# A change to a kernel

A Trainium2 kernel in Tile for eight cores. Each change is traced through the code before it is run; then its result is given, and at the end why.

## The inputs

From the reference program:

~~~python
D_MODEL = 1024
BATCH = 1
SEQ = 512
DEPTH = 1
HEAD_DIM_A = 64
WIDTH_A = D_MODEL // 2
N_HEADS_A = WIDTH_A // HEAD_DIM_A
HEAD_DIM_B = 64
WIDTH_B = D_MODEL // 2
N_HEADS_B = WIDTH_B // HEAD_DIM_B
CONV_K = 5
CHUNK = 64
N_DIR = 2
N_GROUPS = 4
EXPERTS_PER_GROUP = 8
N_EXPERTS = N_GROUPS * EXPERTS_PER_GROUP
TOP_K = 2
D_EXPERT = D_MODEL // 4
N_MOD = 6
EPS = 1e-6
NEG_INF = -1e30
SPLIT_WIDTHS = (3 * WIDTH_A, WIDTH_A, 2 * N_DIR * N_HEADS_A,
                2 * WIDTH_B, WIDTH_B, WIDTH_B, 2 * N_DIR * N_HEADS_B, 2 * D_MODEL)
D_IN = sum(SPLIT_WIDTHS)
SPLIT_POINTS = tuple(sum(SPLIT_WIDTHS[: i + 1]) for i in range(len(SPLIT_WIDTHS) - 1))
kernel_name = "hybrid_gdn_mlstm_hiermoe_adaln"
~~~

## The kernel

This version passes the check below. Parts that the changes do not touch are left out, as marked.

~~~python
from concourse import mybir
import concourse.bass as bass
from concourse.kernels.custom_comms.mesh import tile_mesh_allgather_device, tile_mesh_alltoall_device
DEBUG = False
DBG_NAMES = []
BF = mybir.dt.bfloat16
F16 = mybir.dt.float16
F32 = mybir.dt.float32
I32 = mybir.dt.int32
ALU = mybir.AluOpType
ACTF = mybir.ActivationFunctionType
AX = mybir.AxisListType
# ... lines 13 to 19 left out
def kernel(tc, ins, outs):
    nc = tc.nc
    V, S, T, P, Q = nc.vector, nc.scalar, nc.tensor, nc.gpsimd, nc.sync
# ... lines 23 to 34 left out
    def bmid(ap, n):
        sh = list(ap.shape)
        return ap.unsqueeze(1).to_broadcast([sh[0], n] + sh[1:])
# ... lines 38 to 42 left out
    def LN(*a, **k):
        chained(lambda: S.activation(*a, func=ACTF.Ln, **k))
    def TANH(*a, **k):
        chained(lambda: S.activation(*a, func=ACTF.Tanh, **k))
    def LNEXP():
        chained(lambda: S.preload_act_table_set("natural_log_exp_and_others"))
    root = ExitStack()
    cp = root.enter_context(tc.sbuf_pool(name="const", bufs=1))
    psp = root.enter_context(tc.psum_pool(name="ps", bufs=8))
    def ps(dtype=F32, w=None):
        return psp.tile([128, w or (512 if dtype == F32 else 1024)], dtype, name="mm", tag="mm")
# ... lines 54 to 59 left out
    identh = cp.tile([128, 128], F16, name="identh")
# ... lines 61 to 67 left out
    mod2 = cp.tile([128, 4, 512], F16, name="mod2")
# ... lines 69 to 76 left out
    mg = cp.tile([128, 16, 64], F16, name="mg")
    orecv = cp.tile([128, 8, 64], F16, name="orecv")
    e1 = cp.tile([128, 1], F32, name="e1")
    pa_stack = ExitStack()
    pa = pa_stack.enter_context(tc.sbuf_pool(name="phA", bufs=1))
    x = pa.tile([128, 4, 1024], BF, name="x", tag="x")
    hnT = pa.tile([128, 8, 512], F16, name="hnT")
    wh = pa.tile([128, 8, 512], BF, name="wh")
    wm = pa.tile([128, 8, 256], BF, name="wm")
    aw1 = pa.tile([128, 8, 256], BF, name="aw1", tag="aw1")
    wgt = pa.tile([128, 8, 64], BF, name="wgt")
    cv = pa.tile([8, 128], BF, name="cv")
    cv2 = pa.tile([10, 128], BF, name="cv2")
    vcc = pa.tile([16, 128], BF, name="vcc")
    gn2 = pa.tile([128, 512], BF, name="gn2")
    abr = pa.tile([128, 256], BF, name="abr")
# ... lines 93 to 104 stand in the diff
    c1h = c1.__enter__()
    P.memset(identh[:], 0.0)
    P.affine_select(out=identh[:], in_=identh[:], compare_op=ALU.not_equal, fill=1.0, base=0,
                    pattern=[[-1, 128]], channel_multiplier=1)
    V.memset(vcc[:], 0.0)
# ... lines 110 to 117 stand in the diff
    P.iota(xi[:], pattern=[[1, 128]], base=0, channel_multiplier=0)
    gsi = pa.tile([2, 128], I32, name="gsi")
    P.iota(gsi[:], pattern=[[1, 128]], base=0, channel_multiplier=0)
    for j, nm in enumerate(["gdn_dt_bias", "mlstm_f_bias", "mlstm_i_bias", "gdn_a_log"]):
        Q.dma_start(cbx[:, j, :], ins[nm][0])
    Zf = pa.tile([128, 512], F32, name="Zf")
    Gc = pa.tile([36, 512], F32, name="Gc")
    selR = pa.tile([100, 4, 128], F32, name="selR")
    selC = pa.tile([100, 8], F32, name="selC")
    P.memset(wg4[:], 0.0)
    P.memset(Gc[:], 0.0)
    P.memset(Zf[:], 0.0)
    xps = []
    for ti in range(3):
# ... lines 132 to 134 left out
        xps.append(xp)
# ... lines 136 to 138 left out
        P.affine_select(out=selR[:, j, :], in_=selR[:, j, :], compare_op=ALU.not_equal, fill=val, base=-r,
                        pattern=[[0, 128]], channel_multiplier=1)
    def sel_c(r, c_, val):
        P.affine_select(out=selC[:], in_=selC[:], compare_op=ALU.not_equal, fill=val,
                        base=-(8 * r + c_), pattern=[[1, 8]], channel_multiplier=8)
# ... lines 144 to 155 left out
    P.affine_select(out=mf[:], in_=mf[:], compare_op=ALU.is_ge, fill=NEG, base=0,
                    pattern=[[1, 128]], channel_multiplier=-1)
    P.affine_select(out=mb[:], in_=mb[:], compare_op=ALU.is_ge, fill=NEG, base=0,
                    pattern=[[-1, 128]], channel_multiplier=1)
    P.memset(onesh[:], 1.0)
    P.memset(tri[:], 1.0)
    P.affine_select(out=tri[:], in_=tri[:], compare_op=ALU.is_ge, fill=0.0, base=0,
                    pattern=[[1, 128]], channel_multiplier=-1)
    P.memset(pairm[:], 0.0)
    for o_ in (-64, 0, 64):
        P.affine_select(out=pairm[:], in_=pairm[:], compare_op=ALU.not_equal, fill=1.0, base=o_,
                        pattern=[[-1, 128]], channel_multiplier=1)
    P.tensor_copy(identf[:], identh[:])
# ... lines 169 to 175 left out
    mfb = pa.tile([128, 128], BF, name="mfb")
    P.tensor_copy(mfb[:], mf[:])
    P.tensor_copy(mbb[:], mb[:])
    vb = pa.tile([128, 4, 65], F16, name="vb")
    P.memset(vb[:, :, 64:65], 1.0)
    Q.dma_start(wgt[:, :, 0:32], win[:, :, 2048:2080])
    Q.dma_start(wgt[:, :, 32:64], win[:, :, 4128:4160])
    Q.dma_start(vcc[0:5, :].rearrange("p (j c) -> p j c", j=2),
                gc.rearrange("f (j c) -> f j c", j=3)[:, 0:2, bass.ds(pq * 64, 64)])
    Q.dma_start(vcc[5:10, :].rearrange("p (j c) -> p j c", j=2),
                mc.rearrange("f (j c) -> f j c", j=2)[:, :, bass.ds(pq * 64, 64)])
    Q.dma_start(vcc[10:15, 0:64], gc[:, bass.ds(pq * 64 + 1024, 64)])
    for i, o in enumerate([0, 512]):
        Q.dma_start(wh[:, :, i * 64:(i + 1) * 64], win[:, :, bass.ds(pq * 64 + o, 64)])
    Q.dma_start(vcc[15:16, 0:64], ins["gdn_norm_g"][:, :])
    Q.dma_start(vcc[15:16, 64:128], ins["mlstm_norm_g"][:, bass.ds(pq * 64, 64)])
# ... lines 192 to 196 left out
    S.activation(cth[:], cT[:, 0:8], ACTF.Exp, scale=-1.0)
    V.tensor_scalar(cth[:], cth[:], 1.0, None, ALU.add)
# ... lines 199 to 215 left out
    V.tensor_scalar(rr_[:, 5:6], rr_[:, 4:5], -1.0, 1.0, ALU.mult, ALU.add)
# ... lines 217 to 219 left out
    V.tensor_tensor(sgn[:], rr_[:, 1:2], rr_[:, 2:3], ALU.add)
    V.tensor_scalar(sgn[:], sgn[:], -2.0, 1.0, ALU.mult, ALU.add)
# ... lines 222 to 237 left out
    scr = pa.tile([128, 1024], BF, name="scr", tag="sg", bufs=5)
    scr2 = pa.tile([128, 1024], BF, name="scr2", tag="sg", bufs=5)
    def stat(t):
        if t < 3:
            S.activation(scr[:], x[:, t, :], ACTF.Square, accum_out=ssq[:, t:t + 1])
        else:
            V.scalar_tensor_tensor(scr2[:], x[:, t, :], 1.0, x[:, t, :], ALU.mult, ALU.mult, accum_out=ssq[:, t:t + 1])
    def rstd(t):
        LN(rst[:, t:t + 2], ssq[:, t:t + 2], scale=1.0 / 1024, bias=e1[:])
        S.activation(rst[:, t:t + 2], rst[:, t:t + 2], ACTF.Exp, scale=-0.5)
# ... lines 248 to 252 left out
    lge = pa.tile([128, 8, 128], F16, name="lge", tag="da", bufs=2)
    lm = pa.tile([128, 7, 128], F16, name="lm")
# ... lines 255 to 257 left out
    T.transpose(vp1[:, 0:10], cv2[:], identb[0:10, 0:10])
# ... lines 259 to 264 left out
    for _ in range(7):
        T.matmul(warm[:], lhsT=identh[:], rhs=xf[:].bitcast(F16)[:, 0:256].unsqueeze(1).to_broadcast([128, 2, 256]), start=True, stop=True)
    modl = pa.tile([128, 2], F32, name="modl")
    V.tensor_tensor(modl[:], mp[:, 0:2], cT[:, 8:10], ALU.add)
    (rsem,) = c1h.sems
    n1 = c1h.remote_dma_broadcast_einops(mod1[:].rearrange("p (r j) -> p r j", j=2), modl[:], remote_sem=rsem, repeat="R p f -> S p R f")
# ... lines 271 to 298 left out
    for t in range(2, 4):
        V.tensor_scalar(dg[:, t, :], identh[:], rst[:, t:t + 1], None, ALU.mult)
    A1 = pa.tile([128, 8], F32, name="A1")
    V.scalar_tensor_tensor(A1[:], mod1[:, 8:16], 1.0, cT[:, 10:18], ALU.add, ALU.mult)
    wgv = wgt[:].rearrange("p k (a d j h) -> p k a d j h", a=2, d=2, j=2)
    wg4v = wg4[:].rearrange("p k (q r) -> p k q r", q=4)
    for (a_, j_, q0, r_) in [(0, 0, 0, 0), (0, 0, 0, 2), (1, 1, 0, 1), (1, 1, 0, 3), (1, 0, 2, 1), (0, 1, 2, 2)]:
        P.tensor_copy(wg4v[:, :, q0:q0 + 2, r_], wgv[:, :, a_, :, j_, bass.ds(pp_, 1)].squeeze(3))
    gp = ps()
    def gate_mm(k):
        T.matmul(gp[:, 0:512], lhsT=wg4[:, k, :], rhs=hnT[:, k, :], start=k == 0, stop=k == 7)
# ... lines 310 to 316 left out
    for k in range(8):
# ... lines 318 to 322 left out
        if k % 2 == 0:
            S.activation(hnT[:, k, :], tp[:, 0:512], ACTF.Identity, scale=A1[:, k:k + 1], bias=mod1[:, k:k + 1])
        else:
            V.tensor_scalar(hnT[:, k, :], tp[:, 0:512], A1[:, k:k + 1], mod1[:, k:k + 1], ALU.mult, ALU.add)
        if k == 2:
            vp2 = ps(BF)
            T.transpose(vp2[:, 0:16], vcc[:], identb[0:16, 0:16])
            S.copy(vecT[:, 38:54], vp2[:, 0:16])
# ... lines 331 to 335 left out
            S.copy(cbs[:], cbp[:, 0:32].rearrange("p (a h) -> p a h", a=4))
# ... lines 337 to 341 left out
    P.tensor_copy(cb4[:], cbs[:, :, bass.ds(pp_, 1)].squeeze(2))
    dW = pa.tile([128, 15, 128], BF, name="dW")
    def dws(ti):
        for i in range(5 * ti, 5 * ti + 5):
            P.tensor_scalar(dW[:, i, :], identb[:], vecT[:, 38 + i:39 + i], None, ALU.mult)
# ... lines 347 to 357 left out
    dbg("hnT", hnT[:])
# ... lines 359 to 362 left out
    V.tensor_reduce(sb[:], cbm[:], AX.X, ALU.add)
    S.activation(coef[:], cb4[:, 3:4], ACTF.Exp)
    V.tensor_tensor(coef[:], coef[:], mk[:, 0:1], ALU.mult)
    V.tensor_tensor(coef[:], rr_[:, 1:2], coef[:], ALU.subtract)
    feats = {}
    pcs = {}
    r4 = lambda ap: ap.rearrange("p (i f) -> p i f", i=4)
    def proj(ti):
        pj = ps()
        for k in range(8):
            T.matmul(pj[:], lhsT=wh[:, k, ti * 128:(ti + 1) * 128], rhs=hnT[:, k, :], start=k == 0, stop=k == 7)
        return pj
    def conv_mm(ti):
        pc = ps()
        for i in range(5):
            T.matmul(pc[:], lhsT=dW[:, ti * 5 + i, :], rhs=xps[ti][:, i:i + 512], start=i == 0, stop=i == 4)
        pcs[ti] = pc
    def tanh_half(src, name, p0=0, p1=128):
        sg_ = pa.tile([128, 512], F32, name=name, tag="sg", bufs=5)
        TANH(sg_[p0:p1], src[p0:p1], scale=0.5)
        return sg_
    sgs = {}
    def silu_a(ti):
        hp = 64 if ti == 2 else 128
        sgs[ti] = tanh_half(pcs[ti], f"sg{ti}", 0, hp)
    def silu_b(ti):
        hp = 64 if ti == 2 else 128
        ft = pa.tile([128, 512], F16, name=f"ft{ti}")
        feats[ti] = ft
        V.scalar_tensor_tensor(ft[0:hp, :], sgs[ti][0:hp, :], 1.0, pcs[ti][0:hp, :], ALU.add, ALU.mult)
# ... lines 393 to 398 left out
    def rowb(j):
        rp = ps()
        T.matmul(rp[:], lhsT=selR[0:(100 if j >= 2 else 36), j, :], rhs=(Zf[0:100, :] if j >= 2 else Gc[:]), start=True, stop=True)
        return rp
    cols = pa.tile([128, 4, 6], F32, name="cols")
    Dd = {j: pa.tile([128, 4, 128], F16, name=f"Dd{j}") for j in range(4)}
    Do = {j: pa.tile([128, 768], F16, name=f"Do{j}") for j in range(4)}
    das = {}
    def ddiag_a(j, rp):
        das[j] = da = pa.tile([128, 4, 128], F32, name=f"da{j}", tag="da", bufs=2)
        mm_ = (mf if j % 2 == 0 else mb)
        for i in range(4):
            V.scalar_tensor_tensor(da[:, i, :], rp[:, i * 128:(i + 1) * 128], cols[:, i, j:j + 1], mm_[:], ALU.add, ALU.add)
    def ddiag_b(j):
        S.activation(Dd[j][:], das[j][:], ACTF.Exp)
    def doff(j, rp, i):
        if j % 2 == 0 and i < 3:
            S.activation(Do[j][:, FO[i]:FO[i] + 384 - 128 * i], rp[:, 128 * (i + 1):512], ACTF.Exp, bias=cols[:, i, j:j + 1])
        if j % 2 == 1 and i > 0:
            S.activation(Do[j][:, BO[i]:BO[i] + 128 * i], rp[:, 0:128 * i], ACTF.Exp, bias=cols[:, i, j:j + 1])
    A2A = "R p S f -> S p R f"
    c2 = tc.collective(replica_groups=G8, shared_outs=[mod2[:], mg[:], orecv[:]], sems=3)
    c2h = c2.__enter__()
    pj0 = proj(0)
    ab = pa.tile([128, 512], F32, name="ab", tag="sg", bufs=5)
    z = pa.tile([128, 512], F32, name="z", tag="sg", bufs=5)
    sp = pa.tile([128, 512], F32, name="sp", tag="sp")
    S.activation(ab[:], gp[:], ACTF.Abs, scale=sgn[:], bias=sb[:])
    V.tensor_scalar(z[:], gp[:], sgn[:], sb[:], ALU.mult, ALU.add)
    S.activation(ab[:], ab[:], ACTF.Exp, scale=-1.0, bias=raw[:, 2:3])
    LN(ab[:], ab[:], bias=1.0)
    S.copy(xps[0][:, 2:514], pj0[:])
    S.preload_act_table_set("exp_and_others")
    V.tensor_tensor(lm[:], lge[:, 1:8, :], lge[:, 0:7, :], ALU.subtract)
    V.scalar_tensor_tensor(sp[:], z[:], raw[:, 1:2], ab[:], ALU.max, ALU.add)
    lg = pa.tile([36, 512], F32, name="lg")
    V.tensor_scalar(lg[:], sp[0:36, :], coef[0:36, :], None, ALU.mult)
# ... lines 436 to 438 left out
    LNEXP()
    S.copy(xps[1][:, 2:514], pj1[:])
    V.tensor_tensor_scan(Gc[0:4, :], lg[0:4, :], lg[0:4, :], 0.0, ALU.add, ALU.bypass)
    silu_b(0)
    sq = pa.tile([128, 512], BF, name="sq")
    V.tensor_tensor(sq[:], feats[0][:], feats[0][:], ALU.mult)
    V.tensor_tensor_scan(Gc[32:36, ::-1], lg[32:36, ::-1], lg[32:36, ::-1], 0.0, ALU.add, ALU.bypass)
    pj2 = ps()
    def pj2_u(k):
        T.matmul(pj2[:], lhsT=wh[:, k, 256:384], rhs=hnT[:, k, :], start=k == 0, stop=k == 7)
    sqp = ps()
    T.matmul(sqp[:], lhsT=blk[:], rhs=sq[:], start=True, stop=True)
    for k in range(4):
        pj2_u(k)
    def rmask(j, mk_):
        rm = ps()
        T.matmul(rm[:], lhsT=selR[0:36, j, :], rhs=Gc[:], start=True, stop=False)
# ... lines 456 to 463 stand in the diff
    S.preload_act_table_set("exp_and_others")
    cps = ps()
    for t in range(4):
        T.matmul(cps[:, t * 2:(t + 1) * 2], lhsT=Zf[0:36, t * 128:(t + 1) * 128], rhs=selC[0:36, 0:2], start=True, stop=True)
    qT = pa.tile([64, 512], F16, name="qT")
    kT = pa.tile([64, 512], F16, name="kT")
    V.tensor_tensor(kT[:], feats[0][64:128, :], rs[64:128, :], ALU.mult)
    V.tensor_copy(cols[:, :, 0:2], cps[:, 0:8].rearrange("p (a b) -> p a b", a=4))
# ... lines 472 to 485 stand in the diff
    Cms = {}
# ... lines 487 to 503 stand in the diff
        for i, f in enumerate(fns):
            last = i == len(fns) - 1
            task(name if last else f"{name}#{i}", "PE", cost, f, list(deps) if i == 0 else [f"{name}#{i - 1}"], bank=name if i == 0 else None, rel=rel)
    def ready(t):
        for d_ in t["deps"]:
            if d_ not in emitted:
                return False
            sl_, en_ = emitted[d_]
            if en_ != t["eng"] and sl_ >= st["slot"]:
                return False
        return True
    def pump(**budget):
        st["slot"] += 1
        for eng, bud in budget.items():
            used = 0.0
            again = True
            while again and used < bud:
                again = False
                for t in tasks:
                    if t["eng"] != eng or not ready(t) or (used and used + t["cost"] > bud + 0.05):
                        continue
                    if t["bank"] and len(live) >= MAXL:
                        continue
                    if t["bank"]:
                        live[t["bank"]] = set(t["rel"])
                    t["fn"]()
                    emitted[t["name"]] = (st["slot"], eng)
                    tasks.remove(t)
                    for b_ in list(live):
                        live[b_].discard(t["name"])
                        if not live[b_]:
                            del live[b_]
                    used += t["cost"]
                    again = True
                    break
    def flush():
        while tasks:
            n_ = len(tasks)
            pump(PE=1.0, ACT=.6, DVE=.6, POOL=1.2)
            pump(PE=1.0, ACT=.6, DVE=.6, POOL=1.2)
            assert len(tasks) < n_, [t["name"] for t in tasks]
    bk_ = {}
    def mmb(name, **kw):
        def fn():
            if name not in bk_:
                bk_[name] = ps()
            T.matmul(bk_[name][:], **kw)
        return fn
    Co = [pa.tile([128, 768], F16, name=f"Co{d}") for d in range(2)]
    va = pa.tile([128, 4, 64], F16, name="va")
    bk = pa.tile([64, 512], F16, name="bk")
    feats2 = pa.tile([128, 512], F16, name="ft2")
    feats[2] = feats2
    blkT = lambda t_, i: t_[:, i * 128:(i + 1) * 128]
    def strip(dst, src, i, d, Dsrc, sc=None, eng=None):
        o, w, lo = (FO[i], 384 - 128 * i, 128 * (i + 1)) if d == 0 else (BO[i], 128 * i, 0)
        if sc is None:
            (eng or V).tensor_tensor(dst[:, o:o + w], src[:, lo:lo + w], Dsrc[:, o:o + w], ALU.mult)
        else:
# ... lines 563 to 588 stand in the diff
        silu_a(1)
    task("sg1", "ACT", .48, sg1, ["conv1"])
    task("silu1", "DVE", .6, lambda: silu_b(1), ["sg1"])
    for i in (0, 3, 1, 2):
        ds_ = [d for d in range(2) if has(i, d)]
# ... lines 594 to 629 stand in the diff
            task(f"doff{j}_{i}", "ACT", .14 + .0009 * swid(i, j - 2), lambda i=i, j=j: doff(j, rps[j], i), [f"rps{j}", "cols2"])
    task("bk", "DVE", .2, lambda: V.tensor_copy(bk[:], feats[1][64:128, :]), ["silu1"])
    def qbd_f():
        bk_["qbd"] = q_ = ps()
        for i in range(4):
            T.matmul(blkT(q_, i), lhsT=blkT(bk, i), rhs=feats[1][0:64, i * 128:(i + 1) * 128], start=True, stop=True)
    task("qbd", "PE", .25, qbd_f, ["bk", "silu1"], "qbd", ["Pd2", "Pd3"])
    for j in (2, 3):
        task(f"Pd{j}", "DVE", .6, lambda j=j: V.scalar_tensor_tensor(Dd[j][:], r4(bk_["qbd"][:]), 1.0 / 32, Dd[j][:], ALU.mult, ALU.mult), ["qbd", f"Dd{j}"])
    for i in (0, 3, 1, 2):
        ds_ = [d for d in range(2) if has(i, d)]
        def qb_f(i=i):
            bk_[f"qb{i}"] = ps()
            T.matmul(bk_[f"qb{i}"][:], lhsT=blkT(bk, i), rhs=feats[1][0:64, :], start=True, stop=True)
        task(f"qb{i}", "PE", .22, qb_f, ["bk", "silu1"], f"qb{i}", [f"Po{2 + d}_{i}" for d in ds_])
        for d in ds_:
            task(f"Po{2 + d}_{i}", "DVE", .08 + .001 * swid(i, d), lambda i=i, d=d: strip(Do[2 + d], bk_[f"qb{i}"], i, d, Do[2 + d], 1.0 / 32), [f"qb{i}", f"doff{2 + d}_{i}"])
    mms("pz", [mmb("pz", lhsT=wh[:, k, 384:512], rhs=hnT[:, k, :], start=k == 0, stop=k == 7) for k in range(8)], .22, [], ["sgz", "GTa"])
    def sgz():
        sgs["z"] = tanh_half(bk_["pz"], "sgz")
    task("sgz", "ACT", .48, sgz, ["pz"])
    task("GTa", "DVE", .6, lambda: V.scalar_tensor_tensor(GT[0:64, :], sgs["z"][0:64, :], 1.0, bk_["pz"][0:64, :], ALU.add, ALU.mult), ["sgz"])
    task("GTb", "DVE", .34, lambda: V.tensor_scalar(GT[64:128, :], sgs["z"][64:128, :], 1.0, None, ALU.add), ["sgz"])
    em = pa.tile([128, 4, 2], F32, name="em")
    task("em", "ACT", .1, lambda: S.activation(em[:], cols[:, :, 4:6], ACTF.Exp), ["cols2"])
# ... lines 655 to 657 left out
    def pblk(j, i, jt):
        if i == jt:
            return Dd[j][:, i, :]
        o = foff(i, jt) if j % 2 == 0 else boff(i, jt)
        return Do[j][:, o:o + 128]
    def op_f(d):
        bk_[f"op{d}"] = q_ = ps()
        for j in range(4):
            lst = list(range(j + 1)) if d == 0 else list(range(j, 4))
            for n_, i in enumerate(lst):
                T.matmul(q_[:, j * 65:(j + 1) * 65], lhsT=pblk(2 + d, i, j), rhs=vb[:, i, :], start=n_ == 0, stop=n_ == len(lst) - 1)
    opv = lambda d: bk_[f"op{d}"][:, 0:260].rearrange("p (j f) -> p j f", j=4)
    for d in range(2):
        task(f"op{d}", "PE", .4, lambda d=d: op_f(d), ["vb", f"Pd{2 + d}"] + [f"Po{2 + d}_{i}" for i in range(4) if has(i, d)], f"op{d}", [f"hbm{d}"])
        task(f"abs{d}", "ACT", .05, lambda d=d: S.activation(dns[d][:], opv(d)[:, :, 64:65], ACTF.Abs), [f"op{d}"])
        task(f"max{d}", "DVE", .2, lambda d=d: V.tensor_tensor(dns[d][:], dns[d][:], em[:, :, d:d + 1], ALU.max), [f"abs{d}", "em"])
        task(f"rec{d}", "DVE", .2, lambda d=d: V.reciprocal(dns[d][:], dns[d][:]), [f"max{d}"])
        task(f"hbm{d}", "DVE", .34, lambda d=d: V.tensor_tensor((hb_ if d == 0 else hb2)[:], opv(d)[:, :, 0:64], dns[d][:].to_broadcast([128, 4, 64]), ALU.mult), [f"rec{d}"])
    mu = pa.tile([128, 4], F32, name="mu")
    sst = pa.tile([128, 8], F32, name="sst")
    task("hb1", "DVE", .4, lambda: V.tensor_tensor(hb_[:], hb_[:], hb2[:], ALU.add), ["hbm0", "hbm1"])
    task("hb2", "DVE", .4, lambda: V.tensor_reduce(mu[:], hb_[:], AX.X, ALU.add), ["hb1"])
    task("hb3", "DVE", .2, lambda: V.tensor_scalar(mu[:], mu[:], -1.0 / 64, None, ALU.mult), ["hb2"])
    task("hb4", "DVE", .4, lambda: V.tensor_tensor(hb_[:], hb_[:], bc(mu[:], 64), ALU.add), ["hb3"])
# ... lines 682 to 694 stand in the diff
        T.matmul(bk_["mod2"][h * 64:(h + 1) * 64, 0:256], lhsT=cact[:, k:k + 1].to_broadcast([128, 64]), rhs=aw2[:, k, h, :], start=k == 0, stop=k == 7)
    mms("mod2", [lambda h=h, k=k: mod2_mm(h, k) for h in range(2) for k in range(8)], .11, [], ["modl2"])
# ... lines 697 to 702 stand in the diff
            T.matmul(blkT(tp0, i), lhsT=UU[d][:, i, :], rhs=identh[:], start=True, stop=True)
        S.copy(TT[d][:], r4(tp0[:]))
    def level(lev):
        b = 1 << lev
        def sub(ap, par):
            return ap.rearrange("p (n two b) -> p n two b", two=2, b=b)[:, :, par, :]
        allsub = lambda ap, par: ap.rearrange("p i (n two b) -> p (i n) two b", two=2, b=b)[:, :, par, :]
        pview = lambda q_, lo: q_[:, lo:lo + 256].rearrange("p (m b) -> p m b", b=b)
        n_ = (lev - 1) * 2
        Vs = [(Vs_a[:, n_ + d, :] if lev < 3 else Vs_b[:, n_ - 4 + d, :]).rearrange("p (i f) -> p i f", i=4) for d in range(2)]
        vps, tps = {}, {}
        for d in (1, 0):
            vps[d] = ps()
            for i in range(4):
                T.matmul(vps[d][:, i * 64:(i + 1) * 64], lhsT=Cms[lev, d][:, i, :], rhs=sub(TT[d][:, i, :], d), start=True, stop=True)
            S.copy(allsub(Vs[d], d), pview(vps[d], 0))
        if lev < 6:
# ... lines 720 to 741 stand in the diff
    yy = [pa.tile([128, 4, 64], F16, name=f"yy{d}") for d in range(2)]
    def need(*names):
        while any(n_ not in emitted for n_ in names):
            want = set(names)
            grow = True
            while grow:
                grow = False
                for t in tasks:
                    if t["name"] in want:
                        for d_ in t["deps"]:
                            if d_ not in emitted and d_ not in want:
                                want.add(d_)
                                grow = True
            rest = [t for t in tasks if t["name"] not in want]
            keep = [t for t in tasks if t["name"] in want]
            tasks[:] = keep
            pump(PE=1.0, ACT=1.0, DVE=1.0, POOL=1.0)
            tasks.extend(rest)
    def sub_a(step, d):
        c_ = step if d == 0 else 3 - step
        if step > 0:
            ap_ = ps()
            prev = list(range(c_)) if d == 0 else list(range(3, c_, -1))
            T.matmul(ap_[:, 0:64], lhsT=identh[:], rhs=va[:, c_, :], start=True, stop=False)
            for n_, s_ in enumerate(prev):
                o = foff(s_, c_) if d == 0 else boff(s_, c_)
                T.matmul(ap_[:, 0:64], lhsT=Co[d][:, o:o + 128], rhs=yy[d][:, s_, :], start=False, stop=n_ == len(prev) - 1)
            r_ = pa.tile([128, 64], F16, name=f"r{d}", tag=f"r{d}", bufs=2)
            (V.tensor_copy if d == 0 else S.copy)(r_[:], ap_[:, 0:64])
            return r_[:]
        return va[:, c_, :]
    def sub_b(step, d, rhs):
        c_ = step if d == 0 else 3 - step
        yp = ps()
        T.matmul(yp[:, 0:64], lhsT=UU[d][:, c_, :], rhs=rhs, start=True, stop=True)
        (V.tensor_copy if d == 0 else S.copy)(yy[d][:, c_, :], yp[:, 0:64])
    need("va", *[f"Co{d}_{i}" for d in range(2) for i in range(4) if has(i, d)])
    MAXL = 5
# ... lines 780 to 789 stand in the diff
    need(*[f"P{x_}{d}_{i}" for d in range(2) for i in range(4) for x_ in "do" if x_ == "d" or has(i, d)])
    oa = ps()
    for j in range(4):
# ... lines 793 to 798 stand in the diff
    oav = r4(oa[:, 0:256])
    os_ = pa.tile([128, 4, 64], F32, name="os_")
    S.activation(os_[:], oav, ACTF.Square)
    V.tensor_reduce(sst[:, 4:8], os_[:], AX.X, ALU.add)
# ... lines 803 to 808 stand in the diff
    otp = ps(F16)
    for t in range(4):
        T.transpose(otp[:, t * 128:(t + 1) * 128], on[:, t, :], identh[:])
    osend = pa.tile([128, 512], F16, name="osend", tag="Cm1", bufs=3)
# ... lines 813 to 818 stand in the diff
    c2.__exit__(None, None, None)
    V.scalar_tensor_tensor(A2[:], mod2[:, 2, :], 1.0, gn2[:], ALU.add, ALU.mult)
    pa_stack.close()
    pb = root.enter_context(tc.sbuf_pool(name="phB", bufs=1, reuse_waits="tile"))
    wd = pb.tile([128, 4, 2, 1024], BF, name="wd")
    hall = pb.tile([128, 4, 1024], F16, name="hall")
    cm4 = pb.tile([128, 4, 4], F16, name="cm4")
    KP = [(0, 4), (4, 6), (6, 8)]
    yrecv = [pb.tile([128, 8, (b_ - a_) * 64], BF, name=f"yrecv{i}") for i, (a_, b_) in enumerate(KP)]
    fall = [pb.tile([128, 8, 256], BF, name=f"fall{i}") for i in range(2)]
    c3 = tc.collective(replica_groups=G8, shared_outs=[hall[:], cm4[:], yrecv[0][:], yrecv[1][:], yrecv[2][:], fall[0][:], fall[1][:]], sems=8)
    c3h = c3.__enter__()
    for e in range(4):
        Q.dma_start(wd[:, e], ins["w_down"][0][e].rearrange("(k p) f -> p k f", p=128))
# ... lines 833 to 841 left out
    for g in range(2):
# ... lines 843 to 850 left out
        V.tensor_tensor(yt[:, sl], yv[0], mg[:, 4 * g:4 * g + 4, :], ALU.mult)
        V.tensor_tensor(yt2[:, sl], yv[1], mg[:, 8 + 4 * g:12 + 4 * g, :], ALU.mult)
        V.tensor_tensor(yT[:, sl], yt[:, sl], yt2[:, sl], ALU.add)
# ... lines 854 to 856 left out
        for j in range(4):
            T.transpose(stp[:, j * 128:(j + 1) * 128], mod2[:, 1, j * 128:(j + 1) * 128], identh[:])
        for j in range(4):
            T.transpose(stp[:, 512 + j * 128:512 + (j + 1) * 128], mod2[:, 3, j * 128:(j + 1) * 128], identh[:])
        gt2 = pb.tile([128, 2, 4], F32, name="gt2")
        S.copy(gt2[:], stp[:, 512:1024].rearrange("p (j h i) -> p h j i", j=4, h=2)[:, :, :, 0])
        sh2T = pb.tile([128, 4, 2, 64], F16, name="sh2T")
        S.copy(sh2T[:], stp[:, 0:512].rearrange("p (j h i) -> p j h i", j=4, h=2))
# ... lines 865 to 876 left out
    S.copy(l0[:], l0p[0:64, 0:36])
    V.tensor_tensor(tmp[:], op2[:], mod2[:, 0, :], ALU.mult)
    V.tensor_tensor(hT[:], tmp[:], xo[:], ALU.add)
    dbg("hT", hT[:])
    def rms(src, i):
        S.activation(scq[:], src[:], ACTF.Square, accum_out=st2[:, i:i + 1])
        sp_ = ps()
        T.matmul(sp_[:, 0:1], lhsT=pairm[:], rhs=st2[:, i:i + 1], start=True, stop=True)
        LN(st2[:, i + 1:i + 2], sp_[:, 0:1], scale=1.0 / 1024, bias=e1[:])
        S.activation(st2[:, i + 1:i + 2], st2[:, i + 1:i + 2], ACTF.Exp, scale=-0.5)
# ... lines 887 to 890 left out
    for j in range(4):
        T.transpose(htp[:, j * 128:(j + 1) * 128], ht2[:, j * 128:(j + 1) * 128], identh[:])
# ... lines 893 to 897 left out
    V.scalar_tensor_tensor(hs[:], ht2[:], rr, mod2[:, 1, :], ALU.mult, ALU.add)
    dbg("hs", hs[:])
    for h in range(2):
        c3h.remote_dma_broadcast_einops(hall[:, :, h * 512:(h + 1) * 512], hs[h * 64:(h + 1) * 64, :], remote_sem=c3h.sems[0], repeat="R (a p) f -> S (R p) a f", sizes={"a": 4})
    lg_ = pb.tile([64, 36], F32, name="lg_")
    V.scalar_tensor_tensor(lg_[:], lp[0:64, 0:36], rr[0:64], l0[:], ALU.mult, ALU.add)
# ... lines 904 to 914 left out
    V.tensor_tensor(em_[:], lg_[:, 4:36].rearrange("p (g e) -> p g e", g=4), bc(ge[:], 8), ALU.add)
# ... lines 916 to 919 left out
    S.activation(gx[:], lg_[:, 0:4], ACTF.Exp, bias=gm[:, 1:2], accum_out=gm[:, 2:3])
    S.activation(ex[:], emf, ACTF.Exp, bias=gm[:, 3:4])
# ... lines 922 to 925 left out
    c3h.remote_dma_broadcast_einops(cm4[:], cmb[:].rearrange("p (s f) -> p s f", s=8), remote_sem=c3h.sems[1], rearrange="R (a p) S f -> S (R p) a f", sizes={"a": 4})
    c3h.wait_inc(c3h.sems[1], 16, acquire=[cm4[:]])
    c3h.wait_inc(c3h.sems[0], 32, acquire=[hall[:]])
    S.preload_act_table_set("silu_and_others")
# ... lines 930 to 947 left out
    def gather(OH):
        xg = pb.tile([128, 8, 4 * CAP], F16, name="xg", tag="xg")
        for k in range(8):
# ... lines 951 to 953 left out
            (S.copy if k % 2 else V.tensor_copy)(xg[:, k, :], xp_[:, 0:4 * CAP])
        return xg
    def slots(OH):
# ... lines 957 to 962 left out
        V.tensor_tensor(wsm[:], wsp[:, 0:4 * NB].rearrange("p (j e) -> p j e", j=NB), bmid(emask[:], NB), ALU.mult)
        V.tensor_reduce(ws[:], wsm[:], AX.X, ALU.add)
        OT = pb.tile([128, NB, 512], F16, name="OT", tag="OT")
        for j in range(NB):
            tp_ = ps(F16)
            for a in range(4):
                T.transpose(tp_[:, a * 128:(a + 1) * 128], ohb(OH, a)[:, j * 128:(j + 1) * 128], identh[:])
            (S.copy if j % 2 else V.tensor_copy)(OT[:, j, :].rearrange("p (s a q) -> p a s q", s=8, a=4), tp_[:, 0:512].rearrange("p (a s q) -> p a s q", a=4, s=8))
# ... lines 971 to 980 left out
            sg = pb.tile([128, 2 * CAP], F32, name="sgm", tag="sgm", bufs=2)
# ... lines 982 to 1060 left out
    for i, (ka, kb) in enumerate(KP):
# ... lines 1062 to 1065 left out
        c3h.remote_dma_broadcast_einops(yrecv[i][:], ysend[i][:].rearrange("p s k i -> p s (k i)"), remote_sem=c3h.sems[2 + i], rearrange=A2A)
# ... lines 1067 to 1069 left out
    for i, (ka, kb) in enumerate(KP):
        c3h.wait_inc(c3h.sems[2 + i], 16, acquire=[yrecv[i][:]])
# ... lines 1072 to 1078 left out
    for i in range(2):
        V.scalar_tensor_tensor(ob[i][:], yps[:, i * 256:(i + 1) * 256], rr2, gfr[:, i * 256:(i + 1) * 256], ALU.mult, ALU.mult)
        c3h.remote_dma_broadcast_einops(fall[i][:], ob[i][:], remote_sem=c3h.sems[5 + i], repeat="R p f -> S p R f")
    for i in range(2):
        c3h.wait_inc(c3h.sems[5 + i], 16, acquire=[fall[i][:]])
# ... lines 1084 to 1087 left out
~~~

## The check

Each version is built for the chip and then run in the instruction-level simulator with its race detector on. The run must end, and the outputs must be finite and agree with the reference within bounds. A version can fail by a data race, a semaphore race, a deadlock, NaN or inf, wrong values, a read of memory that it has not written, or a refusal by the build. The simulator fills memory that was never written with NaN and refuses most reads of bytes that still belong to an earlier tile. Tile gives a tile its slot at its first write; tiles of one tag take their slots in the order in which the code first writes them, while other ready work may be reordered; a deadlock over slots is found when the kernel is built.

## Change 1, to the kernel above

~~~diff
--- before.py
+++ after.py
@@ -93,12 +93,14 @@
     wg4 = pa.tile([128, 8, 128], BF, name="wg4", tag="wg4")
     cbx = pa.tile([2, 4, 8], BF, name="cbx")
     Q.dma_start(cv[:], ins["c"].rearrange("o (k p) -> (o k) p", p=128))
-    LNEXP()
     xv = ins["x"][0].rearrange("(t p) d -> p t d", p=128)
-    Q.dma_start(x[:, 0:2, :], xv[:, 0:2, :])
     pq = Q.partition_id()
     ps_ = S.partition_id()
+    S.dma_start(cv2[0:2, :], ins["ada_b"][0][bass.ds(ps_ * 256, 256)].rearrange("(k p) -> k p", p=128))
+    S.dma_start(cv2[2:10, :], ins["norm_mix_g"].rearrange("o (k p) -> (o k) p", p=128))
+    LNEXP()
     Q.dma_start(aw1[:], ins["ada_w"][0][:, bass.ds(pq * 256, 256)].rearrange("(k p) e -> p k e", p=128))
+    Q.dma_start(x[:, 0:2, :], xv[:, 0:2, :])
     Q.dma_start(x[:, 2:4, :], xv[:, 2:4, :])
     win = ins["w_in"][0].rearrange("(k p) e -> p k e", p=128)
     c1 = tc.collective(replica_groups=G8, shared_outs=[mod1[:]], sems=1)
@@ -110,8 +112,6 @@
     V.tensor_copy(identb[:], identh[:])
     gc = ins["gdn_conv_w"][0]
     mc = ins["mlstm_conv_w"][0]
-    S.dma_start(cv2[0:2, :], ins["ada_b"][0][bass.ds(ps_ * 256, 256)].rearrange("(k p) -> k p", p=128))
-    S.dma_start(cv2[2:10, :], ins["norm_mix_g"].rearrange("o (k p) -> (o k) p", p=128))
     pcol = pa.tile([128, 1], I32, name="pcol")
     P.iota(pcol[:], pattern=[[0, 1]], base=0, channel_multiplier=1)
     xi = pa.tile([128, 128], I32, name="xi")
@@ -456,8 +456,7 @@
         T.matmul(r4(rm[:]), lhsT=identb[:], rhs=bmid(mk_[:], 4), start=False, stop=True)
         return rm
     rm1 = rmask(1, mbb)
-    V.tensor_tensor(Zf[32:36, :], sp[96:100, :], Gc[32:36, :], ALU.add)
-    V.tensor_tensor(Zf[0:32, :], sp[64:96, :], Gc[0:32, :], ALU.add)
+    V.tensor_tensor(Zf[0:36, :], sp[64:100, :], Gc[0:36, :], ALU.add)
     rs = pa.tile([128, 512], F32, name="rs", tag="sg", bufs=5)
     LN(rs[:], sqp[:], bias=e4[:])
     S.activation(rs[:], rs[:], ACTF.Exp, scale=-0.5)
@@ -472,14 +471,13 @@
     kkd = ps()
     for i in range(4):
         T.matmul(kkd[:, i * 128:(i + 1) * 128], lhsT=kT[:, i * 128:(i + 1) * 128], rhs=kT[:, i * 128:(i + 1) * 128], start=True, stop=True)
-    rm0 = rmask(0, mfb)
     rps = {0: rowb(0)}
     for k in range(4, 8):
         pj2_u(k)
-    for d, rm in ((1, rm1), (0, rm0)):
-        for i in range(4):
-            S.activation(Dd[d][:, i, :], rm[:, i * 128:(i + 1) * 128], ACTF.Exp, bias=cols[:, i, d:d + 1])
-    V.tensor_tensor_scan(Zf[64:68, :], Zf[0:4, :], Zf[0:4, :], 0.0, ALU.max, ALU.bypass)
+    km0 = pa.tile([128, 4, 128], F16, name="km0")
+    V.tensor_tensor(km0[:], r4(kkd[:]), bmid(lm[:, 0, :], 4), ALU.mult)
+    for i in range(4):
+        S.activation(Dd[1][:, i, :], rm1[:, i * 128:(i + 1) * 128], ACTF.Exp, bias=cols[:, i, 1:2])
     Cd = [pa.tile([128, 4, 128], F16, name=f"Cd{d}") for d in range(2)]
     TT = [pa.tile([128, 4, 128], F16, name=f"TT{d}") for d in range(2)]
     UU = [pa.tile([128, 4, 128], F16, name=f"UU{d}") for d in range(2)]
@@ -487,17 +485,23 @@
     def cmask(lev, d, eng):
         Cms[lev, d] = pa.tile([128, 4, 128], F16, name=f"Cm{lev}{d}", tag=f"Cm{d}", bufs=3)
         eng.tensor_tensor(Cms[lev, d][:], Cd[d][:], bmid(lm[:, lev, :], 4), ALU.mult)
-    for d in (1, 0):
-        V.tensor_tensor(Cd[d][:], r4(kkd[:]), Dd[d][:], ALU.mult)
-        V.tensor_tensor(UU[d][:], Cd[d][:], bmid(lm[:, 0, :], 4), ALU.mult)
+    def uinit(d):
+        V.tensor_tensor(UU[d][:], km0[:], Dd[d][:], ALU.mult)
         V.tensor_tensor(UU[d][:], UU[d][:], bmid(identh[:], 4), ALU.add)
-        if d == 1:
-            cmask(1, 1, V)
-    for lev in (1, 2, 3):
+    uinit(1)
+    ddiag_a(0, rps[0])
+    ddiag_b(0)
+    V.tensor_tensor(Cd[1][:], r4(kkd[:]), Dd[1][:], ALU.mult)
+    cmask(1, 1, V)
+    uinit(0)
+    V.tensor_tensor(Cd[0][:], r4(kkd[:]), Dd[0][:], ALU.mult)
+    for lev in (1, 2):
         cmask(lev, 0, P)
+    P.tensor_tensor(qT[:], feats[0][0:64, :], rs[0:64, :], ALU.mult)
+    cmask(3, 0, P)
     tasks, emitted, live = [], {}, {}
     st = {"slot": 0}
-    MAXL = 4
+    MAXL = 3
     def task(name, eng, cost, fn, deps=(), bank=None, rel=()):
         tasks.append(dict(name=name, eng=eng, cost=cost, fn=fn, deps=list(deps), bank=bank, rel=rel))
     def mms(name, fns, cost, deps=(), rel=()):
@@ -563,26 +567,38 @@
             V.scalar_tensor_tensor(dst[:, o:o + w], src[:, lo:lo + w], sc, Dsrc[:, o:o + w], ALU.mult, ALU.mult)
     has = lambda i, d: (i < 3) if d == 0 else (i > 0)
     swid = lambda i, d: (384 - 128 * i) if d == 0 else 128 * i
-    for n_, j in enumerate(("doff0",)):
-        for i in range(3):
-            task(f"doff0_{i}", "ACT", .14 + .0009 * swid(i, 0), lambda i=i: doff(0, rps[0], i))
+    def rps_f(j):
+        rps[j] = rowb(j)
     live["rps0"] = {f"doff0_{i}" for i in range(3)}
+    for i in range(3):
+        task(f"doff0_{i}", "ACT", .14 + .0009 * swid(i, 0), lambda i=i: doff(0, rps[0], i))
     live["pj2"] = {"xps2"}
     task("xps2", "DVE", .6, lambda: V.tensor_copy(xps[2][:, 2:514], pj2[:]))
-    task("qT", "POOL", 1.1, lambda: P.tensor_tensor(qT[:], feats[0][0:64, :], rs[0:64, :], ALU.mult))
-    mms("conv2", [mmb("conv2", lhsT=dW[:, 10 + i, :], rhs=xps[2][:, i:i + 512], start=i == 0, stop=i == 4) for i in range(5)], .22, ["xps2"], ["sg2", "ftv", "silu2"])
+    mms("conv2", [mmb("conv2", lhsT=dW[:, 10 + i, :], rhs=xps[2][:, i:i + 512], start=i == 0, stop=i == 4) for i in range(5)], .22, ["xps2"], ["sg2", "silu2"])
     def sg2():
         pcs[2] = bk_["conv2"]
         silu_a(2)
     task("sg2", "ACT", .48, sg2, ["conv2"])
-    task("ftv", "ACT", .48, lambda: S.copy(feats2[64:128, :], pcs[2][64:128, :]), ["sg2"])
     task("silu2", "DVE", .6, lambda: V.scalar_tensor_tensor(feats2[0:64, :], sgs[2][0:64, :], 1.0, pcs[2][0:64, :], ALU.add, ALU.mult), ["sg2"])
     def rps1_f():
         rps[1] = rowb(1)
     task("rps1", "PE", 1.06, rps1_f, [], "rps1", [f"doff1_{i}" for i in (1, 2, 3)])
     for i in (1, 2, 3):
         task(f"doff1_{i}", "ACT", .14 + .0009 * swid(i, 1), lambda i=i: doff(1, rps[1], i), ["rps1"])
+    task("Mf", "DVE", 1.12, lambda: V.tensor_tensor_scan(Zf[64:68, :], Zf[0:4, :], Zf[0:4, :], 0.0, ALU.max, ALU.bypass))
     task("Mb", "DVE", 1.12, lambda: V.tensor_tensor_scan(Zf[96:100, ::-1], Zf[32:36, ::-1], Zf[32:36, ::-1], 0.0, ALU.max, ALU.bypass))
+    qks = {}
+    for i in range(4):
+        ds_ = [d for d in range(2) if has(i, d)]
+        def qev(i=i):
+            qks[i] = pa.tile([128, 512], F16, name=f"qk{i}", tag="qk", bufs=3)
+            S.copy(qks[i][:], bk_[f"qk{i}"][:])
+        mms(f"qk{i}", [mmb(f"qk{i}", lhsT=blkT(kT, i), rhs=qT[:], start=True, stop=True)], .22, [], [f"qe{i}"])
+        task(f"qe{i}", "ACT", .48, qev, [f"qk{i}"])
+        for d in range(2):
+            task(f"Pd{d}_{i}", "POOL", .38, lambda i=i, d=d: P.tensor_tensor(Dd[d][:, i, :], blkT(qks[i], i), Dd[d][:, i, :], ALU.mult), [f"qe{i}"])
+        for d in ds_:
+            task(f"Po{d}_{i}", "POOL", .1 + .002 * swid(i, d), lambda i=i, d=d: strip(Do[d], qks[i], i, d, Do[d], None, P), [f"qe{i}", f"Co{d}_{i}"])
     mms("conv1", [mmb("conv1", lhsT=dW[:, 5 + i, :], rhs=xps[1][:, i:i + 512], start=i == 0, stop=i == 4) for i in range(5)], .22, [], ["sg1", "silu1"])
     def sg1():
         pcs[1] = bk_["conv1"]
@@ -594,36 +610,25 @@
         mms(f"kk{i}", [mmb(f"kk{i}", lhsT=blkT(kT, i), rhs=kT[:], start=True, stop=True)], .22, [], [f"Co{d}_{i}" for d in ds_])
         for d in ds_:
             task(f"Co{d}_{i}", "DVE", .08 + .001 * swid(i, d), lambda i=i, d=d: strip(Co[d], bk_[f"kk{i}"], i, d, Do[d], -1.0), [f"kk{i}", f"doff{d}_{i}"])
-    def vtp_f():
-        bk_["vtp"] = v_ = ps(F16)
-        for t in range(4):
-            T.transpose(v_[:, t * 128:(t + 1) * 128], feats2[:, t * 128:(t + 1) * 128], identh[:])
-    task("vtp", "PE", .25, vtp_f, ["silu2", "ftv"], "vtp", ["va", "vb"])
-    task("va", "DVE", .2, lambda: V.tensor_copy(va[:], r4(bk_["vtp"][:, 0:512])[:, :, 0:64]), ["vtp"])
-    task("vb", "DVE", .2, lambda: V.tensor_copy(vb[:, :, 0:64], r4(bk_["vtp"][:, 0:512])[:, :, 64:128]), ["vtp"])
     def cps2_f():
         bk_["cps2"] = c_ = ps()
         for t in range(4):
             T.matmul(c_[:, t * 4:(t + 1) * 4], lhsT=Zf[0:100, t * 128:(t + 1) * 128], rhs=selC[:, 2:6], start=True, stop=True)
-    task("cps2", "PE", .4, cps2_f, ["Mb"], "cps2", ["cols2"])
+    task("cps2", "PE", .4, cps2_f, ["Mb", "Mf"], "cps2", ["cols2"])
     task("cols2", "DVE", .08, lambda: V.tensor_copy(cols[:, :, 2:6], bk_["cps2"][:, 0:16].rearrange("p (a b) -> p a b", a=4)), ["cps2"])
-    qks = {}
-    for i in range(4):
-        ds_ = [d for d in range(2) if has(i, d)]
-        def qev(i=i):
-            qks[i] = pa.tile([128, 512], F16, name=f"qk{i}", tag="qk", bufs=3)
-            S.copy(qks[i][:], bk_[f"qk{i}"][:])
-        mms(f"qk{i}", [mmb(f"qk{i}", lhsT=blkT(kT, i), rhs=qT[:], start=True, stop=True)], .22, ["qT"], [f"qe{i}"])
-        task(f"qe{i}", "ACT", .48, qev, [f"qk{i}"])
-        for d in range(2):
-            task(f"Pd{d}_{i}", "POOL", .38, lambda i=i, d=d: P.tensor_tensor(Dd[d][:, i, :], blkT(qks[i], i), Dd[d][:, i, :], ALU.mult), [f"qe{i}"])
-        for d in ds_:
-            task(f"Po{d}_{i}", "POOL", .1 + .002 * swid(i, d), lambda i=i, d=d: strip(Do[d], qks[i], i, d, Do[d], None, P), [f"qe{i}", f"Co{d}_{i}"])
+    def vtp_f(h):
+        bk_[f"vt{h}"] = v_ = ps(F16)
+        for t in range(4):
+            T.transpose(v_[:, t * 64:(t + 1) * 64], (xps[2][64:128, 2 + t * 128:2 + (t + 1) * 128] if h else feats2[0:64, t * 128:(t + 1) * 128]), identh[h * 64:h * 64 + 64, h * 64:h * 64 + 64])
+    task("vt0", "PE", .15, lambda: vtp_f(0), ["silu2"], "vt0", ["va"])
+    task("va", "DVE", .2, lambda: V.tensor_copy(va[:], r4(bk_["vt0"][:, 0:256])), ["vt0"])
+    task("vt1", "PE", .15, lambda: vtp_f(1), ["xps2"], "vt1", ["vb"])
+    task("vb", "DVE", .2, lambda: V.tensor_copy(vb[:, :, 0:64], r4(bk_["vt1"][:, 0:256])), ["vt1"])
     for j in (2, 3):
         js = [i for i in range(4) if has(i, j - 2)]
         def rb(j=j):
             rps[j] = rowb(j)
-        task(f"rps{j}", "PE", 1.06, rb, ["Mb"], f"rps{j}", [f"da{j}"] + [f"doff{j}_{i}" for i in js])
+        task(f"rps{j}", "PE", 1.06, rb, ["Mb", "Mf"], f"rps{j}", [f"da{j}"] + [f"doff{j}_{i}" for i in js])
         task(f"da{j}", "DVE", 1.04, lambda j=j: ddiag_a(j, rps[j]), [f"rps{j}", "cols2"])
         task(f"Dd{j}", "ACT", .52, lambda j=j: ddiag_b(j), [f"da{j}"])
         for i in js:
@@ -682,13 +687,6 @@
     task("hb5", "DVE", .4, lambda: V.tensor_tensor(hb2[:], hb_[:], hb_[:], ALU.mult), ["hb4"])
     task("hb6", "DVE", .4, lambda: V.tensor_reduce(sst[:, 0:4], hb2[:], AX.X, ALU.add), ["hb5"])
     msend = pa.tile([128, 8, 2, 64], F16, name="msend", tag="wg4")
-    for j in range(2):
-        mms(f"mrg{j}", [mmb(f"mrg{j}", lhsT=wm[:, k, j * 128:(j + 1) * 128], rhs=hnT[:, k, :], start=k == 0, stop=k == 7) for k in range(8)], .22, [], [f"sgm{j}"])
-        def sgm(j=j):
-            sgs[f"m{j}"] = tanh_half(bk_[f"mrg{j}"], f"sgm{j}")
-        task(f"sgm{j}", "ACT", .48, sgm, [f"mrg{j}"])
-        task(f"ms{j}", "POOL", .6, lambda j=j: P.tensor_scalar(msend[:, :, j, :], sgs[f"m{j}"][:].rearrange("p (s i) -> p s i", s=8), 0.5, 0.5, ALU.mult, ALU.add), [f"sgm{j}"])
-    task("msend", "POOL", .3, lambda: c2h.remote_dma_broadcast_einops(mg[:].rearrange("p (r j) i -> p r (j i)", j=2), msend[:].rearrange("p s j i -> p s (j i)"), remote_sem=c2h.sems[1], rearrange=A2A), ["ms0", "ms1"])
     def mod2_mm(h, k):
         if "mod2" not in bk_:
             bk_["mod2"] = ps()
@@ -697,6 +695,13 @@
     modl2 = pa.tile([128, 256], F16, name="modl2")
     task("modl2", "DVE", .34, lambda: V.tensor_tensor(modl2[:], bk_["mod2"][:, 0:256], abr[:], ALU.add), ["mod2"])
     task("mod2s", "POOL", .3, lambda: c2h.remote_dma_broadcast_einops(mod2[:].rearrange("p v (r f) -> p (v r) f", r=2), modl2[:], remote_sem=c2h.sems[0], repeat="R p f -> S p R f"), ["modl2"])
+    def add_mrg(j):
+        mms(f"mrg{j}", [mmb(f"mrg{j}", lhsT=wm[:, k, j * 128:(j + 1) * 128], rhs=hnT[:, k, :], start=k == 0, stop=k == 7) for k in range(8)], .22, [], [f"sgm{j}"])
+        def sgm(j=j):
+            sgs[f"m{j}"] = tanh_half(bk_[f"mrg{j}"], f"sgm{j}")
+        task(f"sgm{j}", "ACT", .48, sgm, [f"mrg{j}"])
+        task(f"ms{j}", "POOL", .6, lambda j=j: P.tensor_scalar(msend[:, :, j, :], sgs[f"m{j}"][:].rearrange("p (s i) -> p s i", s=8), 0.5, 0.5, ALU.mult, ALU.add), [f"sgm{j}"])
+    add_mrg(0)
     for d in (1, 0):
         tp0 = ps()
         for i in range(4):
@@ -720,22 +725,23 @@
             cmask(lev + 1, 1, V)
         if lev < 4:
             cmask(lev + 3, 0, P)
-        pump(PE=.55, ACT=.3, DVE=.3, POOL=.9)
+        pump(PE=.7, ACT=.5, DVE=.6, POOL=.9)
         for d in (1, 0):
-            tps[d] = ps()
-            pv, pu = d, 1 - d
+            pv = d
             if lev < 6:
+                tps[d] = ps()
                 for i in range(4):
                     o = tps[d][:, i * 64:(i + 1) * 64]
                     T.matmul(o, lhsT=identh[:], rhs=sub(TT[d][:, i, :], pv), start=True, stop=False)
                     T.matmul(o, lhsT=UU[d][:, i, :], rhs=sub(Vs[d][:, i, :], pv), start=False, stop=True)
                 S.copy(allsub(TT[d][:], pv), pview(tps[d], 0))
+        ups = ps()
         for d in (1, 0):
-            pv, pu = d, 1 - d
             for i in range(4):
-                T.matmul(tps[d][:, 256 + i * 64:256 + (i + 1) * 64], lhsT=Vs[d][:, i, :], rhs=sub(UU[d][:, i, :], pu), start=True, stop=True)
-            V.tensor_tensor(allsub(UU[d][:], pu), pview(tps[d], 256), allsub(UU[d][:], pu), ALU.add)
-        pump(PE=.45, ACT=.5, DVE=.7, POOL=.9)
+                T.matmul(ups[:, d * 256 + i * 64:d * 256 + (i + 1) * 64], lhsT=Vs[d][:, i, :], rhs=sub(UU[d][:, i, :], 1 - d), start=True, stop=True)
+        for d in (1, 0):
+            V.tensor_tensor(allsub(UU[d][:], 1 - d), pview(ups, d * 256), allsub(UU[d][:], 1 - d), ALU.add)
+        pump(PE=.45, ACT=.5, DVE=.6, POOL=.9)
     for lev in range(1, 7):
         level(lev)
     dbg("UU0", UU[0][:]); dbg("UU1", UU[1][:])
@@ -780,10 +786,10 @@
     for step in range(4):
         r_ = [sub_a(step, 0), sub_a(step, 1)]
         if step:
-            pump(PE=.4, ACT=.5, DVE=.5, POOL=1.2)
+            pump(PE=.9, ACT=.8, DVE=.8, POOL=1.2)
         sub_b(step, 0, r_[0])
         sub_b(step, 1, r_[1])
-        pump(PE=.4, ACT=.5, DVE=.5, POOL=1.2)
+        pump(PE=.9, ACT=.8, DVE=.8, POOL=1.2)
     dbg("yy0", yy[0][:]); dbg("yy1", yy[1][:])
     dbg("cols", cols[:])
     print("left", [t["name"] for t in tasks])
@@ -793,6 +799,9 @@
         lst = [(0, i) for i in range(j + 1)] + [(1, i) for i in range(j, 4)]
         for n_, (d, i) in enumerate(lst):
             T.matmul(oa[:, j * 64:(j + 1) * 64], lhsT=pblk(d, i, j), rhs=yy[d][:, i, :], start=n_ == 0, stop=n_ == len(lst) - 1)
+    keep_ = [t for t in tasks if t["name"].startswith(("mod2", "modl2"))]
+    late_ = [t for t in tasks if t["name"] in ("sgm0", "ms0")]
+    tasks[:] = [t for t in tasks if t not in keep_ and t not in late_]
     flush()
     LNEXP()
     on = pa.tile([128, 4, 128], F16, name="on", tag="Cm0", bufs=3)
@@ -803,6 +812,12 @@
     LN(sst[:, 0:4], sst[:, 0:4], scale=1.0 / 64, bias=e1[:])
     LN(sst[:, 4:8], sst[:, 4:8], scale=1.0 / 64, bias=e64[:])
     S.activation(sst[:], sst[:], ACTF.Exp, scale=-0.5)
+    S.preload_act_table_set("exp_and_others")
+    tasks.extend(late_)
+    add_mrg(1)
+    task("msend", "POOL", .3, lambda: c2h.remote_dma_broadcast_einops(mg[:].rearrange("p (r j) i -> p r (j i)", j=2), msend[:].rearrange("p s j i -> p s (j i)"), remote_sem=c2h.sems[1], rearrange=A2A), ["ms0", "ms1"])
+    tasks.extend(keep_)
+    pump(PE=1.8)
     V.tensor_tensor(on[:, :, 0:64], oav, bc(sst[:, 4:8], 64), ALU.mult)
     V.tensor_tensor(on[:, :, 64:128], hb_[:], bc(sst[:, 0:4], 64), ALU.mult)
     dbg("on", on[:])
@@ -813,6 +828,7 @@
     V.scalar_tensor_tensor(osend[:], otp[:, 0:512], gcol[:], GT[:], ALU.mult, ALU.mult)
     dbg("osend", osend[:])
     c2h.remote_dma_broadcast_einops(orecv[:], osend[:].rearrange("p (s i) -> p s i", s=8), remote_sem=c2h.sems[2], rearrange=A2A)
+    flush()
     c2h.wait_inc(c2h.sems[0], 16, acquire=[mod2[:]])
     c2h.wait_inc(c2h.sems[1], 16, acquire=[mg[:]])
     c2h.wait_inc(c2h.sems[2], 16, acquire=[orecv[:]])
~~~

### Trace

1. Hunks in order.
- Load hunks: the `x[:, 0:2, :]` load, both `cv2` loads and `LNEXP()` move.
- `Zf`: two adds become one over rows 0:36.
- `rm0` goes, `km0` (F16, 1,024 B per partition) arrives, and the `Zf[64:68]` scan leaves straight-line code.
- `uinit`, `ddiag_a(0, ...)` (tag "da", bufs 2), reordered `Cd`, `cmask`, `qT`; `MAXL` 4 to 3.
- Tasks: `qT` and `ftv` go; `Mf` is new; `qk` precedes `kk`; `vtp` splits into `vt0`/`vt1`.
- `add_mrg` with `mrg0` now, `mrg1` later.
- `level`: `tps` only for lev < 6, and a shared bank `ups`.
- Pump budgets, the `keep_`/`late_` split, a table preload, `pump(PE=1.8)` and a second `flush()`.

2. Loads. `ps_ = S.partition_id()` precedes the `cv2` loads, and rows 0:2 plus 2:10 fill the ten-row tile. `aw1` and `x` go to disjoint tiles. Nothing reads them before the moved lines.

3. `Zf[0:36] = sp[64:100] + Gc[0:36]`. Are 36 partitions from 64 legal? 64+36 is 100, inside 128. The inputs start in quadrants 2 and 0. The Trainium skill's Vector engine page warns of a hang when such an instruction meets a later one on the same second-port quadrant; Tile makes the exposed later instructions wait. The values are the same: rows 0:32 and 32:36 pair with 64:96 and 96:100 exactly as before.

4. Forward decay. Formerly `exp(rm0 + cols)`, where `rm0` was the `Gc` row plus the `mfb` mask. Now `ddiag_a(0, rps[0])` adds `rp`, `cols[:, i, 0:1]` and `mf`, since j % 2 == 0. `rowb(0)` uses `selR[0:36, 0]` and `Gc`, as `rmask(0)` did. `cols[:, :, 0:2]` is copied earlier. Only one tensor is in PSUM. Tag "da": `lge` is 8·128·2 = 2,048 B and `da0` is 4·128·4 = 2,048 B. `lge` was last read by the `lm` subtraction, so the two slots serve `lge`, `da0`, then `da2` and `da3` in turn.

5. `km0` is `kkd * lm0`, then `UU = km0 * Dd + I`. Formerly `UU = (kkd*Dd)*lm0 + I`, the same product in another order with F16 rounding. Each operation has at most one PSUM input. Could a Pool task overwrite `Dd` before `Cd[0]` reads it? `Pd0_i` is traced later, so it waits on that read. Closed.

6. Pool work: `qT` reads `feats[0]` and `rs`, both SBUF. `cmask(3, 0, P)` is the third tile of tag `Cm0` with bufs 3. `Cm4` comes in `level(1)` after `Cms[1, 0]` is used.

7. Scans. `Mf` writes `Zf[64:68]` and `Mb` writes `Zf[96:100]`. `cps2` and `rps2`/`rps3`, which read `Zf[0:100]`, now list both. `rps1` uses `Gc` only. `cps` reads `Zf[0:36]`, complete by then. No reader precedes its scan.

8. Values for `vb`. `vtp_f(1)` transposes `xps[2][64:128, 2+128t : 2+128(t+1)]`. For t = 0 that is columns 2:130, for t = 3 it is 386:514, all written by the `xps2` task. It replaces the convolution's rows 64:128, which is equal if the centre tap is 1 and the others 0. `vcc[10:15, 64:128]` is not loaded from an input; the lines that set the centre tap are left out. An unfiltered mLSTM value agrees with `mlstm_conv_w` holding two parts only. Operand and identity both start at partition 64 and span 64. The output is [128, 64] at column 64t, and `r4` of 0:256 gives [128, 4, 64]. A transpose writes its input dtype into `ps(F16)`, so `xps` must be F16; its declaration is left out. This stays the open operand question.

9. `feats2[64:128]` is now never written. Who reads it? `vt0` takes `[0:64]` and nothing printed takes the rest. Closed.

10. Tag "qk", bufs 3, four tiles. `qk3` needs `qk0` freed by `Po0_0`, which needs `Co0_0`, hence `kk0`, probably traced after `qe3`. Is that a cycle? `kk0` needs a PSUM bank and `kT`; `Co0_0` runs on Vector; `doff0_0` is on ACT and independent of `qe3`, so it may pass it. `qk3`'s PSUM bank stays held meanwhile, one of eight. No instruction in the chain waits on `qe3`.

11. `level`. `ups` holds d=0 in columns 0:256 and d=1 in 256:512, 512 fp32, one bank. Each matmul is a complete start/stop group, so cleared bits cost nothing. Within `tps`, each i opens and finishes before the next opens. `TT` updates use the old `UU`, as before. At lev 6 no `tps` is needed. Banks: vps 2, tps 2, ups 1, live 3, total 8.

12. `need(...)` with `MAXL = 3`: can unwanted banks fill `live` and loop for ever? The kk group has no dependencies and sits early. Only a cheaper task such as `mod2` at .11 can slip into a leftover budget, and it takes one bank. The twelve level pumps offer 6·(.7+.45) = 6.9 PE units against about 5.7 up to the vt tasks. Not reached. Later, `MAXL = 5` plus two `ap_` and `yp` stays at 8.

13. `keep_`/`late_`. The first `flush` runs without `mod2*`, `sgm0`, `ms0`. Remaining `mrg0#k` tasks may still run, and their bank stays live. No remaining task depends on the removed ones, since `msend` is added afterwards. `pump(PE=1.8)` fits `mrg1`'s 8·.22 = 1.76. Banks then: `oa`, `otp`, `mrg0`, `mrg1`, `mod2` at most, 5.

14. The second `flush()` precedes all three `wait_inc` calls, so `mod2s` and `msend` are issued. Their increments go to sems 0 and 1, apart from `orecv`'s sem 2, so no wait can be met by another send. The preload of `exp_and_others` follows the last LN of this phase, and that set holds tanh.

15. Nothing printed yields a fault. Riskiest new access: the transpose straight out of `xps[2][64:128]`, with `["xps2"]` closing its order, while dtype and centre tap rest on omitted lines. Next are the qk-slot chain and the added 1,024 B. The forecast is a pass.

Verdict before the run: it passes the check (chance of passing: 75 in 100).

### Result

The version deadlocked.

~~~text
concourse.bass_interp.DeadlockException: Deadlock detected!
Tile qk3_942 (needed by I-943, InstTensorCopy from kernel.py::595) is waiting for a slot of tag 'qk' of pool 'phA' (bufs=3); all of that tag's slots are held by qk0_848, qk1_883, qk2_905.
If the tiles on a line above must be live at the same time, raise bufs= for their tag or give some of them another tag.
Core 0, ins I-951, InstTensorCopy from kernel.py::723 deadlocked waiting for instruction I-943, InstTensorCopy from kernel.py::595 to start in instruction I-951
Core 0, ins I-957, InstTensorCopy from kernel.py::723 deadlocked waiting for instruction I-951, InstTensorCopy from kernel.py::723 to start in instruction I-957
Core 0, ins I-963, InstActivation from kernel.py::46 deadlocked waiting for instruction I-957, InstTensorCopy from kernel.py::723 to start in instruction I-963
Core 0, ins I-964, InstTensorTensor from kernel.py::599 deadlocked waiting for instruction I-943, InstTensorCopy from kernel.py::595 to complete in instruction I-964
Core 0, ins I-965, InstTensorTensor from kernel.py::599 deadlocked waiting for instruction I-943, InstTensorCopy from kernel.py::595 to complete in instruction I-965
Core 0, ins I-965, InstTensorTensor from kernel.py::599 deadlocked waiting for instruction I-964, InstTensorTensor from kernel.py::599 to start in instruction I-965
Core 0, ins I-967, InstMatmult from kernel.py::741 deadlocked waiting for instruction I-951, InstTensorCopy from kernel.py::723 to complete in instruction I-967
Core 0, ins I-968, InstMatmult from kernel.py::741 deadlocked waiting for instruction I-951, InstTensorCopy from kernel.py::723 to complete in instruction I-968
Core 0, ins I-968, InstMatmult from kernel.py::741 deadlocked waiting for instruction I-967, InstMatmult from kernel.py::741 to start in instruction I-968
Core 0, ins I-969, InstMatmult from kernel.py::741 deadlocked waiting for instruction I-951, I
~~~

## Trying a fix

Step 10 closed this chain wrongly. The message, cut at its end, says that `qk3_942` lacks a slot of `qk` (bufs=3) for I-943, the copy in `qev`. `qk0`'s last reader is `Po0_0`, which needs `Co0_0`. The change lists qk before kk, so `qe3` and the Pool products I-964 and I-965, which wait for I-943 (`Pd0_3` and `Pd1_3`), can precede `Po0_0`. Pool holds order: I-965 waits for I-964 to start. ACT likewise queues I-951 behind I-943. Thus `Po0_0`, traced later, stays behind the products that need `qk3`, and `qk0` is never freed. The repair must give `qk3` a slot independent of `Po0_0`. `km0`, also 1,024 B, is last read in `uinit(0)`, before all tasks: putting it into tag `qk` with bufs=4 supplies that slot without more space or a changed task order.

~~~diff
--- before.py
+++ after.py
@@ -475,5 +475,5 @@
     for k in range(4, 8):
         pj2_u(k)
-    km0 = pa.tile([128, 4, 128], F16, name="km0")
+    km0 = pa.tile([128, 4, 128], F16, name="km0", tag="qk", bufs=4)
     V.tensor_tensor(km0[:], r4(kkd[:]), bmid(lm[:, 0, :], 4), ALU.mult)
     for i in range(4):
@@ -592,5 +592,5 @@
         ds_ = [d for d in range(2) if has(i, d)]
         def qev(i=i):
-            qks[i] = pa.tile([128, 512], F16, name=f"qk{i}", tag="qk", bufs=3)
+            qks[i] = pa.tile([128, 512], F16, name=f"qk{i}", tag="qk", bufs=4)
             S.copy(qks[i][:], bk_[f"qk{i}"][:])
         mms(f"qk{i}", [mmb(f"qk{i}", lhsT=blkT(kT, i), rhs=qT[:], start=True, stop=True)], .22, [], [f"qe{i}"])
~~~

Five tiles now share four slots; `qk0` to `qk2` take the free three and `qk3` follows `km0`, whose readers are traced earlier on Vector. No slot waits for a `Po` task. Space is unchanged: 3 + 1 buffers of 1,024 B become four. What remains is a fault that the deadlock hid, such as a wrong value from the direct `xps[2]` transpose, whose dtype and centre tap rest on left-out lines, or a later slot cycle. A pass is likelier. Chance of passing: 82 in 100.

The patched version passed the check.

The run confirms that the cycle is gone, that the build completes and that the values agree, the direct `xps[2]` transpose included; the patched version was not run on a chip. The patch cures the fault for the check and keeps the changed task order. Its price is one dependence: the `qk` tile in `km0`'s slot waits for the `km0` product in `uinit(0)`. A slot independent of `Po0_0` is not the only possible repair, though the text before the patch says so: an order in which `Po0_0` is traced ahead of the copy into `qk3` would also let `qk0` be freed.

## Why change 1 failed

Tiles of one rotating tag, beyond the slot count, need the last reader of an earlier tile to be able to run before the new tile's first write. The rule comes from the message and the stated slot behaviour. Before the change `qk` also had three slots for four tiles, but its group was listed after `kk` and waited for the task `qT`, so the work that frees a slot had a head start.

On a chip. The build stops while the instructions are being ordered, so no program exists and nothing reaches a chip.

The trace in hindsight. Step 10 found the right place and closed it wrongly: "No instruction in the chain waits on `qe3`". It checked that the data inputs of `kk0`, `Co0_0` and `doff0_0` do not come from `qe3`, and took that for enough. It said that `kk0` was "probably traced after `qe3`", but never asked what stands ahead of `kk0` and `Po0_0` on their own queues.

The printed code gave grounds to ask. `ready` keeps a task off another engine until a later pump, so `Po0_0` is emitted two pumps after `kk0` at the earliest, while `Pd0_3` and `Pd1_3` depend only on `qe3`. The remark that `doff0_0` "may pass" `qe3` did not help: `doff0_0` is listed ahead of the `qk` group, and the message shows ACT work waiting for the copy to start.

Step 15's "Nothing printed yields a fault" is false for the same reason. It also ranked the `xps[2]` transpose above this chain; the patched version keeps that transpose and passes.

Step 12 set the pump budgets against the costs as if every PE unit could be spent. With `MAXL = 3`, a group that needs a bank is held back until a live bank is released, so part of the PE budget goes unused and `kk0` comes later than that sum suggests.

To carry over. When a rotating tag has more tiles than `bufs`, and a change alters the number of tiles or slots, or the order of the writes, the readers or the work the readers depend on, check for each tile past the slot count that all readers and writers of some earlier tile that still holds a slot are traced before the new write. If they are not, list the late reader or writer, its producers and what stands ahead of each on its in-order queue; it is a deadlock only if one of these is the new write or waits for it, directly or through others.
